# A change to a kernel

A Trainium2 kernel in raw Bass. Each change is traced through the code before it is run; then its result is given, and at the end why.

## The inputs

From the reference program:

~~~python
D_MODEL = 1024
BATCH = 1
SEQ = 512
DEPTH = 2
GRID_W = 64
CTX_LEN = 256
N_MIXERS = 4
HEAD_DIM = 64
ROPE_THETA = 10000.0
Q_BLOCK = 128
NORM_EPS = 1e-6
NEG_INF = -1e30
DA_HEADS = D_MODEL // (2 * HEAD_DIM)
DA_V_DIM = 2 * HEAD_DIM
SWA_HEADS = D_MODEL // HEAD_DIM
SWA_KV_HEADS = 4
SWA_WINDOW = 128
GA_HEADS = D_MODEL // HEAD_DIM
GA_KV_HEADS = 4
NA_HEADS = D_MODEL // HEAD_DIM
NA_ROWS = 8
NA_COLS = 16
N_GROUPS = 4
EXPERTS_PER_GROUP = 8
N_EXPERTS = N_GROUPS * EXPERTS_PER_GROUP
TOP_K = 2
D_EXPERT = D_MODEL // 2
MOE_BLOCK = 128
DEPTH_2 = 1
N_MIX_HEADS = D_MODEL // HEAD_DIM
HEADS_PER_MIXER = N_MIX_HEADS // 4
GROUP_WIDTH = HEADS_PER_MIXER * HEAD_DIM
MOBA_BLOCK = 256
MOBA_TOPK = 3
MLA_Q_RANK = D_MODEL // 4
MLA_KV_RANK = D_MODEL // 8
MLA_NOPE = HEAD_DIM
MLA_ROPE = HEAD_DIM // 2
MLA_V = HEAD_DIM
DILATED_BRANCHES = ((128, 1), (512, 4), (2048, 16))
SWA_KV_HEADS_2 = 2
SWA_KV_WIDTH = SWA_KV_HEADS_2 * HEAD_DIM
D_FF = 4 * D_MODEL
EPS = 1e-6
NEG = -1e30
def setup_inputs(seed=0):
    out = dict(first_inputs(seed))
    for name, value in second_inputs(seed + 1).items():
        if name != "x":
            out[name + "_2"] = value
    return out
def setup_inputs(seed=0):
    import zlib
    import numpy as np
    out = dict(_drawn_inputs(seed))
    spreads = {}
    factors = {'norm1_g': 5.55,
     'norm2_g': 3.397,
     'a_subln_g': 3.884,
     'b_sink': 8.0,
     'moe_router_g_b': 4.532,
     'moe_router_e_b': 7.262,
     'attn_norm_g_2': 2.968,
     'moba_q_g_2': 8.0,
     'moba_k_g_2': 8.0,
     'mla_qlat_g_2': 8.0,
     'mla_kvlat_g_2': 6.88,
     'mla_q_g_2': 8.0,
     'mla_k_g_2': 8.0,
     'dil_q_g_2': 8.0,
     'dil_k_g_2': 8.0,
     'swa_q_g_2': 8.0,
     'swa_k_g_2': 8.0,
     'group_out_g_2': 3.757,
     'mlp_norm_g_2': 3.669,
     'swa_sinks_2': 64.0}
    for name, (base, spread) in spreads.items():
        noise = np.random.default_rng([zlib.crc32(name.encode()), seed]).standard_normal(out[name].shape)
        drawn = base * np.exp(spread * noise) if base else spread * noise
        out[name] = jnp.asarray(drawn.astype(out[name].dtype))
    for name, factor in factors.items():
        out[name] = (out[name] * factor).astype(out[name].dtype)
    return out
~~~

## The kernel

This version passes the check below. Parts that the changes do not touch are left out, as marked.

~~~python
import math
from contextlib import ExitStack
import numpy as np
import concourse.bass as bass
from concourse import mybir
F32 = mybir.dt.float32
I32 = mybir.dt.int32
ALU = mybir.AluOpType
ACT = mybir.ActivationFunctionType
AX = mybir.AxisListType
P = 128
D = 1024
KD = D // P
SEQ, CTX = 512, 256
TX, TC = SEQ // P, CTX // P
NT = TX + TC
HD = 64
NH = D // HD
HALVES = (slice(0, HD), slice(HD, P))
NCHUNK = 512
# ... lines 21 to 117 left out
def bcast_rows(vec):
    return vec.partition_broadcast(P)
# ... lines 120 to 138 left out
def enter_layer_0(nc, e, h_t, q_t, k_t, v):
    tiles = list(range(NT))
    items = [(c, t) for c in range(6) for t in tiles]
    kind = lambda c, t: "value" if c >= 4 else "rope" if t >= TC else "plain"
# ... lines 143 to 147 left out
    after = [range(KD + (due[i - 1] if i else 0), KD + due[i]) for i in range(len(items))]
    place = {z: i for i, zs in enumerate(after) for z in zs}
    group_end = {place[KD * g + KD - 1]: g for g in range(1, groups)}
    ring, w_ring, stages = 3, 2, 3
    ahead = 4
    stats = [slice(0, 4), slice(4, NT)]
    with Phase(nc, "qkv0") as ph:
# ... lines 155 to 166 left out
        rope = ph.sb("rope", [P, 2, TX, HD])
# ... lines 168 to 175 left out
        names = ("vec_in g_in ones_in rope_in exp_done act_done step rest_done sq_done summed std_done "
                 "eps_done hat_done hat_turned hat_read slice_used quarter_done quarter_added group_done "
# ... lines 178 to 191 left out
        def _(sp):
# ... lines 193 to 221 left out
            def load_chunk(c):
                if c >= w_ring:
                    sp.wait_ge(s["mm_done"], NT * (c - w_ring + 1))
                for half in range(2):
                    load_half(c, half)
# ... lines 227 to 264 left out
            sp.dma_start(rope[:], e["c_axial"].rearrange("s (t p) d -> p s t d", p=P)).then_inc(
                s["rope_in"], 16)
# ... lines 267 to 271 left out
            todo += [(NT * (c - 1) - 1 if c >= w_ring else -1, 1, load_chunk, c) for c in range(1, 6)]
# ... lines 273 to 405 left out
        def _(dve):
# ... lines 407 to 415 left out
            v_.memset(eps[:], EPS).then_inc(s["eps_done"], 1)
# ... lines 417 to 440 left out
            def sums(part):
                for t in tiles[stats[part]]:
                    dve.wait_ge(s["sq_done"], t + 1)
                    link(v_.tensor_reduce(runs[:, t % 2], sq[:, t % 2].rearrange("p (a b) -> p a b", b=32),
                                          AX.X, ALU.add))
                    v_.tensor_reduce(ss[:, t:t + 1], runs[:, t % 2], AX.X, ALU.add).then_inc(
                        s["summed"], 1)
            def inverse_roots(part):
                dve.wait_ge(s["std_done"], part + 1)
# ... lines 450 to 495 left out
            dve.wait_ge(s["rope_in"], 16)
            j = 0
            for i, (c, t) in enumerate(items):
# ... lines 499 to 502 left out
                else:
# ... lines 504 to 510 left out
                    else:
                        rope_heads(dve, nc, link, dst, src, rope_tmp[:], rope[:, 0, t - TC, :],
                                   rope[:, 1, t - TC, :], 16).then_inc(s["acc_read"], 1)
# ... lines 514 to 518 left out
        def _(act):
            act.wait_ge(s["rest_done"], 1)
            nc.scalar.activation(expn[:], rest[:], ACT.Exp, scale=0.25).then_inc(s["exp_done"], 1)
            act.wait_ge(s["eps_done"], 1)
            def square(t):
                act.wait_ge(x_in[t // 2], 16)
                if t >= 2:
                    act.wait_ge(s["summed"], t - 1)
                nc.scalar.activation(sq[:, t % 2, :], e["res"][:, t, :], ACT.Square).then_inc(
                    s["sq_done"], 1)
            def root(part):
                cols = stats[part]
                act.wait_ge(s["summed"], cols.stop)
                nc.scalar.activation(std[:, cols], ss[:, cols], ACT.Sqrt, scale=1.0 / D,
                                     bias=eps[:]).then_inc(s["std_done"], 1)
# ... lines 534 to 573 left out
def diff_attention(nc, e, q_t, k_t, v, o):
# ... lines 575 to 580 left out
    with Phase(nc, "dif") as ph:
# ... lines 582 to 593 left out
        names = ("zeroed cleared lam_in lam_exp lam_done scored maxed exped combined turned_a turned_b read_a read_b "
# ... lines 595 to 611 left out
        def _(pe):
# ... lines 613 to 630 left out
            def turn_a(g):
                pe.wait_ge(s["combined"], g + 1)
# ... lines 633 to 664 left out
        def _(dve):
# ... lines 666 to 678 left out
            def combine(g):
                width = keys(g) * P
                mix = ratio[:, g % 2:g % 2 + 1]
                dve.wait_ge(s["exped"], 2 * g + 2)
                if g >= 4:
                    dve.wait_ge(s["out_read"], g - 3)
                if g >= 2:
                    dve.wait_ge(s["combined"], g - 1)
                link(nc.vector.reciprocal(inv[:, g % 4, :], total[:, g % 4, :]))
                link(nc.vector.scalar_tensor_tensor(mix, total[:, g % 4, 0:1], lam[:, 3:4],
                                                    inv[:, g % 4, 1:2], ALU.mult, ALU.mult))
                a, b = prob[:, g % 3, 0, 0:width], prob[:, g % 3, 1, 0:width]
                nc.vector.scalar_tensor_tensor(a, b, mix, a, ALU.mult, ALU.add).then_inc(
                    s["combined"], 1)
# ... lines 693 to 695 left out
            for g in range(n):
                combine(g)
# ... lines 698 to 701 left out
        def _(act):
            act.wait_ge(s["lam_done"], 1)
            nc.scalar.activation(lam[:, 0:2], lam[:, 0:2], ACT.Exp).then_inc(s["lam_exp"], 1)
            def exponential(g, m):
                width = keys(g) * P
                if g >= 4:
                    act.wait_ge(s["combined"], g - 3)
# ... lines 709 to 746 left out
def window_attention(nc, e, q_t, k_t, v, o_t):
# ... lines 748 to 766 left out
    with Phase(nc, "swa") as ph:
# ... lines 768 to 777 left out
        names = ("const_in scored masked sunk exped scaled turned read_t weighed out_read step")
# ... lines 779 to 781 left out
        def _(sp):
            sp.dma_start(sinks[:], bcast_rows(e["b_sink"][0])).then_inc(s["const_in"], 16)
            sp.dma_start(masks[:], e["c_band"].rearrange("b p n -> p b n")).then_inc(
                s["const_in"], 16)
            sp.dma_start(e["res"][:, 0, :], bcast_rows(e["final_g"])).then_inc(e["norm2_in"], 16)
            sp.dma_start(e["res"][:, 1, :], bcast_rows(e["attn_norm_g_2"][0])).then_inc(
# ... lines 788 to 840 left out
        def _(dve):
            link = Chain(dve, s["step"])
            v_ = nc.vector
            dve.wait_ge(s["const_in"], 32)
# ... lines 845 to 912 left out
def project_out(nc, e, name, o, tiles, heads, gain, gain_scale, w_dram, gate, norm_gain, shift_scale,
# ... lines 914 to 916 left out
    with Phase(nc, name) as ph:
        w = ph.sb("w", [P, 2, KD, NCHUNK])
        o_t = None if gain is None else ph.sb("o_t", [P, 2, KD, P])
        gates = ph.sb("gates", [P, len(vecs), D]) if vecs else None
# ... lines 921 to 941 left out
        names = ("vec_in g_in sq_done summed std_done eps_done o_done tp_done tp_read mm_done added n_vec_in "
                 "n_sq_done n_summed n_std_done h_done n_tp_done n_tp_read lg_done lg_read step")
# ... lines 944 to 950 left out
        def _(sp):
            if gain is not None:
                sp.dma_start(g[:, 0:gain.shape[0]], bcast_rows(gain)).then_inc(s["g_in"], 16)
# ... lines 954 to 959 left out
            for v in vecs:
                sp.dma_start(gates[:, v, :], bcast_rows(gate(v))).then_inc(s["vec_in"], 16)
            sp.dma_start(n_g[:], bcast_rows(norm_gain)).then_inc(s["n_vec_in"], 16)
            for v in vecs:
                shift, scale = shift_scale(v)
                sp.dma_start(add[:, v, :], bcast_rows(shift)).then_inc(s["n_vec_in"], 16)
                sp.dma_start(mul[:, v, :], bcast_rows(scale)).then_inc(s["n_vec_in"], 16)
            if router:
                for dst, src in [
                        (wr[:, :, 0:NG], e["moe_router_g"][layer].rearrange("(p k) n -> p k n", p=P)),
                        (wr[:, :, NG:], e["moe_router_e"][layer].rearrange("(p k) n -> p k n", p=P)),
                        (bias[:, 0:NG], bcast_rows(e["moe_router_g_b"][layer])),
                        (bias[:, NG:], bcast_rows(e["moe_router_e_b"][layer]))]:
# ... lines 973 to 977 left out
            if store is not None:
                for i, t in enumerate(tiles):
                    sp.wait_ge(s["h_done"], i + 1)
# ... lines 981 to 985 left out
        def _(act):
            def square_slices(i):
                if gain is None or i >= nt:
                    return
                if i >= 1:
                    act.wait_ge(s["summed"], i)
                nc.scalar.activation(sq[:], o[:, i, :], ACT.Square).then_inc(s["sq_done"], 1)
            def root_slices(i):
                if gain is None or i >= nt:
                    return
                act.wait_ge(s["summed"], i + 1)
                nc.scalar.activation(std[:, i, :], ss[:, i, :], ACT.Sqrt, scale=heads / D,
                                     bias=eps[:]).then_inc(s["std_done"], 1)
# ... lines 999 to 1005 left out
            def copy_h(i):
                for half in range(2):
                    act.wait_ge(s["n_tp_done"], 2 * i + half + 1)
# ... lines 1009 to 1024 left out
            act.wait_ge(s["eps_done"], 1)
# ... lines 1026 to 1043 left out
        def _(dve):
            link = Chain(dve, s["step"])
            v = nc.vector
            v.memset(eps[:], EPS).then_inc(s["eps_done"], 1)
            def scale_slices(i):
# ... lines 1049 to 1051 left out
                dve.wait_ge(s["sq_done"], i + 1)
                v.tensor_reduce(ss[:, i, :], sq[:].rearrange("p (h d) -> p h d", h=heads), AX.X,
                                ALU.add).then_inc(s["summed"], 1)
                dve.wait_ge(s["summed"], i + 1)
                rsqrt_mean(v, link, rstd[:, i, :], std[:, i, :], ss[:, i, :], tmp[:, i, :], heads / D,
                           lambda: dve.wait_ge(s["std_done"], i + 1), gain_scale)
# ... lines 1058 to 1066 left out
            def add_products(i):
                for c in range(2):
# ... lines 1069 to 1075 left out
                    link(v.tensor_tensor(part[:], acc[j % 3][:], gates[:, side(tiles[i]), cols],
# ... lines 1077 to 1079 left out
            def normalise_tile(i):
# ... lines 1081 to 1089 left out
                if i >= 2:
                    dve.wait_ge(s["n_tp_done"], 2 * (i - 1))
# ... lines 1092 to 1094 left out
                if not vecs:
                    v.scalar_tensor_tensor(out, e["res"][:, t, :], n_rstd[:, one], n_g[:], ALU.mult,
                                           ALU.mult).then_inc(s["h_done"], 1)
# ... lines 1098 to 1103 left out
                v.tensor_tensor(out, out, add[:, side(t), :].rearrange("p (q k) -> p k q", k=KD),
                                ALU.add).then_inc(s["h_done"], 1)
# ... lines 1106 to 1124 left out
        def _(pe):
# ... lines 1126 to 1150 left out
            def turn_h(i):
                pe.wait_ge(s["h_done"], i + 1)
                for half in range(2):
# ... lines 1154 to 1159 left out
                    tr.then_inc(s["n_tp_done"], 1)
# ... lines 1161 to 1186 left out
        before, iota, rowid, half, rev = (e[x] for x in ("before", "iota", "rowid", "half", "rev"))
# ... lines 1188 to 1281 left out
    ring[name][b] = ring[scope].enter_context(
        nc.sbuf_tensor(f"moe{ring['layer']}_{name}{b}", shape, F32, side="right"))
# ... lines 1284 to 1291 left out
        ring[name] = ring["second"].enter_context(
            nc.sbuf_tensor(f"moe{ring['layer']}_last_{name}", shape, dt, side="right"))
# ... lines 1294 to 1331 left out
def load_chunk(sp, ring, w, widths, c):
    n0 = sum(widths[:c])
    part = w.rearrange("(k p) n -> p k n", p=P)[:, :, n0:n0 + widths[c]]
    sp.dma_start(next_chunks(ring, widths)[c], part).then_inc(ring["next_in"][c], 16)
def enter_1_loads(e, ring, sp):
    (mul, add), (gates, rest) = ([x[:, i] for i in range(2)] for x in next_vectors(ring))
    sp.dma_start(rest[:, 0, :], bcast_rows(e["norm1_g"][1])).then_inc(ring["vec_in"][0], 16)
    for x in range(2):
        shift, scale = norm_vectors(e, 1, 0)(x)
        sp.dma_start(mul[:, x, :], bcast_rows(scale)).then_inc(ring["vec_in"][x], 16)
        sp.dma_start(add[:, x, :], bcast_rows(shift)).then_inc(ring["vec_in"][x], 16)
        if x == 0:
            load_chunk(sp, ring, e["b_w_qkv"][0], [NCHUNK] * 3, 0)
def enter_2_loads(e, ring, sp):
    load_chunk(sp, ring, e["w_in_2"][0], IN2_WIDTHS, 0)
# ... lines 1347 to 1351 left out
def experts(nc, e, layer, tiles, r, ring, head, next_loads):
# ... lines 1353 to 1361 left out
    with Phase(nc, f"moe{layer}") as ph:
# ... lines 1363 to 1394 left out
        ys, gates = tail[:, 0:2, :], tail[:, 2, :]
        part = [gate[0][:], up[0][:]]
        names = ("y_free cleared idx_done turned_x read_x gated upped expd hid_done indexed landed "
                 "turned_h read_h downed y_done step x_step x_tables_done x_slots_done x_read x_ready "
                 "idx_l_done turned_l read_l hits_done y_l_done part_done gates_in ys_in")
# ... lines 1400 to 1410 left out
        def _(sp):
# ... lines 1412 to 1429 left out
            sp.dma_start(gates, bcast_rows(mod_part(e, layer, 5)(0))).then_inc(s["gates_in"], 16)
# ... lines 1431 to 1628 left out
        def _(dve):
# ... lines 1630 to 1753 left out
            dve.wait_ge(s["gates_in"], 16)
# ... lines 1755 to 1763 left out
            link(v.tensor_tensor(ys[:, 0, :], ys[:, 0, :], gates, ALU.mult))
            link(v.tensor_tensor(res, res, ys[:, 0, :], ALU.add))
def mod_part(e, layer, part):
    return lambda v: e["mod_dram"][v, (layer * 6 + part) * D:(layer * 6 + part + 1) * D]
def norm_vectors(e, layer, part):
    return lambda v: (mod_part(e, layer, part)(v), mod_part(e, layer, part + 1)(v))
def routing_tables(nc, stack, scope, layer, nt):
    nb = NE + max_extra(nt)
    new = lambda name, shape, dt=F32, stack=scope: stack.enter_context(
        nc.sbuf_tensor(f"r_{name}{layer}", shape, dt))
    return dict(weight=new("weight", [P, 2, NT], F32, stack), index=new("index", [P, 2, nb + 2], I32),
                expert=new("expert", [1, nb - NE], I32), count=new("count", [1, 1], I32),
                hot=new("hot", [P, 2, nt, NE]), code=new("code", [P, 2, nt]),
                rank=new("rank", [P, 2, nt]), held=new("held", [P, NE]), tg=new("tg", [P, nt, NG]),
                gap=new("gap", [P, nt]))
def layer_0(nc, e, stack):
    tiles = list(range(NT))
    sb = nc.sbuf_tensor
    logits_scope = ExitStack()
    r = routing_tables(nc, stack, logits_scope, 0, NT)
    logits = logits_scope.enter_context(sb("a_logits", [P, NT, NG + NE], F32))
    with sb("a_buffer", [P, NT * D], F32) as buffer:
        h_t = buffer[:].rearrange("p (k n) -> p k n", k=KD)
        o = buffer[:].rearrange("p (t d) -> p t d", t=NT)
        with sb("a_q", [P, 8, NT * P], F32) as q_t, sb("a_k", [P, 8, NT * P], F32) as k_t, \
                sb("a_v", [P, NT, D], F32) as v:
            enter_layer_0(nc, e, h_t, q_t, k_t, v)
            diff_attention(nc, e, q_t, k_t, v, o)
        ring = weight_ring(nc, 0, tiles)
        add_first_slot(nc, ring)
        project_out(nc, e, "out0", o, tiles, 8, e["a_subln_g"][0], 1.0 - LAM_INIT, e["a_w_o"][0],
                    mod_part(e, 0, 2), e["norm2_g"][0], norm_vectors(e, 0, 3), store=e["h_dram"],
                    router=(0, logits), ring=ring)
    add_other_slots(nc, ring)
    with ring["scope"]:
        route(nc, e, 0, tiles, logits, r, ring)
        experts(nc, e, 0, tiles, r, ring, TC, enter_1_loads)
    logits_scope.close()
    return r, ring
def enter_layer_1(nc, e, r, ring, h_t, q_t, k_t, v_t):
    tiles = [*range(TC, NT), *range(TC)]
    items = [(i, c) for i, t in enumerate(tiles) for c in ([0, 1, 2] if t >= TC else [2])]
    first = [next(j for j, it in enumerate(items) if it[0] == i) for i in range(NT)] + [len(items)]
    side = lambda t: 0 if t >= TC else 1
    with Phase(nc, "qkv1") as ph:
        w = next_chunks(ring, [NCHUNK] * 3)
        (mul, add), (gates, rest) = ([x[:, i] for i in range(2)] for x in next_vectors(ring))
        g = rest[:, 0, :]
        rope = ph.sb("rope", [P, 2, TX, HD])
        stage = ph.sb("stage", [P, 3, 8, HD])
        rope_tmp = ph.sb("rope_tmp", [P, 8, HD])
        ys = ph.sb("ys", [P, 2, D])
        h, sq = (ph.sb(x, [P, D]) for x in ("h", "sq"))
        runs, eps = ph.sb("runs", [P, 32]), ph.sb("eps", [P, 1])
        ss, std, rstd, tmp = (ph.sb(x, [P, NT]) for x in ("ss", "std", "rstd", "tmp"))
        acc = [ph.ps(f"acc{i}", [P, NCHUNK]) for i in range(3)]
        tp = [ph.ps(f"tp{i}", [P, 4, P]) for i in range(2)]
        n_tp = [ph.ps(f"n_tp{i}", [P, 4, P]) for i in range(2)]
        names = ("gates_in rope_in y_in combined sq_done summed std_done eps_done h_done n_tp_done "
                 "n_tp_read mm_done acc_read tp_done tp_read step")
        s = {x: ph.sem(x) for x in names.split()}
        block = ph.block()
        @block.gpsimd
        def _(pool):
            scatter_last(nc, e, ring)
        @block.sync
# ... lines 1830 to 1843 stand in the diff
        @block.scalar
        def _(act):
            def square_and_root(i):
                if i >= 1:
                    act.wait_ge(s["combined"], i)
                    act.wait_ge(s["summed"], i)
                nc.scalar.activation(sq[:], e["res"][:, tiles[i], :], ACT.Square).then_inc(
                    s["sq_done"], 1)
                act.wait_ge(s["summed"], i + 1)
                nc.scalar.activation(std[:, i:i + 1], ss[:, i:i + 1], ACT.Sqrt, scale=1.0 / D,
                                     bias=eps[:]).then_inc(s["std_done"], 1)
            def copy_h(i):
                t = tiles[i]
                for half in range(2):
                    act.wait_ge(s["n_tp_done"], 2 * i + half + 1)
                    nc.scalar.copy(h_t[:, 4 * half:4 * half + 4, t * P:(t + 1) * P],
                                   n_tp[half][:]).then_inc(s["n_tp_read"], 1)
            def copy_heads(j):
                i, c = items[j]
                t = tiles[i]
                act.wait_ge(s["tp_done"], j + 1)
                if c == 2:
                    nc.scalar.copy(k_t[:, :, t * P:(t + 1) * P], tp[j % 2][:]).then_inc(
                        s["tp_read"], 1)
                else:
                    cols = slice((t - TC) * P, (t - TC + 1) * P)
                    nc.scalar.activation(q_t[:, 4 * c:4 * c + 4, cols], tp[j % 2][:], ACT.Copy,
                                         scale=-0.125).then_inc(s["tp_read"], 1)
            act.wait_ge(s["eps_done"], 1)
            square_and_root(0)
            copy_h(0)
            for j in range(len(items) + 1):
                i = items[j][0] if j < len(items) else NT
                last = j < len(items) and j == first[i + 1] - 1
                if i + 1 < NT and j == min(first[i] + 1, first[i + 1] - 1):
                    square_and_root(i + 1)
                if last and i + 1 < NT:
                    copy_h(i + 1)
                if j >= 1:
                    copy_heads(j - 1)
        @block.vector
        def _(dve):
            v = nc.vector
            link = Chain(dve, s["step"])
            v.memset(eps[:], EPS).then_inc(s["eps_done"], 1)
            def combine(i):
                t = tiles[i]
                res, a, b = e["res"][:, t, :], ys[:, 0, :], ys[:, 1, :]
                dve.wait_ge(s["y_in"], 16 * i)
                link(v.tensor_scalar(a, a, r["weight"][:, 0, t:t + 1], None, ALU.mult))
                link(v.scalar_tensor_tensor(a, b, r["weight"][:, 1, t:t + 1], a, ALU.mult, ALU.add))
                link(v.tensor_tensor(a, a, gates[:, side(t), :], ALU.mult))
                v.tensor_tensor(res, res, a, ALU.add).then_inc(s["combined"], 1)
            def norm(i):
                t, one = tiles[i], slice(i, i + 1)
                x = side(t)
                if i in (0, TX):
                    dve.wait_ge(ring["vec_in"][x], 16 * (3 - x))
                    link(v.scalar_tensor_tensor(mul[:, x, :], mul[:, x, :], 1.0, g, ALU.add, ALU.mult))
                dve.wait_ge(s["sq_done"], i + 1)
                link(v.tensor_reduce(runs[:], sq[:].rearrange("p (a b) -> p a b", b=32), AX.X,
                                     ALU.add))
                v.tensor_reduce(ss[:, one], runs[:], AX.X, ALU.add).then_inc(s["summed"], 1)
                dve.wait_ge(s["summed"], i + 1)
                rsqrt_mean(v, link, rstd[:, one], std[:, one], ss[:, one], tmp[:, one], 1.0 / D,
                           lambda: dve.wait_ge(s["std_done"], i + 1))
                if i:
                    dve.wait_ge(s["n_tp_done"], 2 * i)
                link(v.scalar_tensor_tensor(h[:], e["res"][:, t, :], rstd[:, one],
                                            mul[:, side(t), :], ALU.mult, ALU.mult))
                v.tensor_tensor(h[:], h[:], add[:, side(t), :], ALU.add).then_inc(s["h_done"], 1)
            def rotate(j):
                i, c = items[j]
                t = tiles[i]
                dve.wait_ge(s["mm_done"], j + 1)
                if j >= 3:
                    dve.wait_ge(s["tp_done"], j - 2)
                dst = stage[:, j % 3, :, :]
                src = acc[j % 3][:].rearrange("p (h d) -> p h d", d=HD)
                if t >= TC:
                    cos, sin = rope[:, 0, t - TC, :], rope[:, 1, t - TC, :]
                if c < 2:
                    rope_heads(dve, nc, link, dst, src, rope_tmp[:], cos, sin, 16).then_inc(
                        s["acc_read"], 1)
                    return
                twice = dst.rearrange("p (g c) d -> p g c d", c=2)
                one, keys = twice[:, :, 0, :], src[:, 0:4, :]
                if t < TC:
                    link(v.tensor_copy(one, keys))
                else:
                    link(rope_heads(dve, nc, link, one, keys, rope_tmp[:, 0:4, :], cos, sin, 16))
# ... lines 1935 to 1948 stand in the diff
        @block.tensor
        def _(pe):
            def turn_h(i):
                pe.wait_ge(s["h_done"], i + 1)
                for half in range(2):
                    if i >= 1:
                        pe.wait_ge(s["n_tp_read"], 2 * i - 1 + half)
                    for q in range(4):
                        k = 4 * half + q
                        tr = nc.tensor.transpose(n_tp[half][:, q, :], h[:, k * P:(k + 1) * P],
                                                 e["ident"][:])
                    tr.then_inc(s["n_tp_done"], 1)
            def turn_heads_of(j):
                pe.wait_ge(s["acc_read"], j + 1)
                if j >= 2:
                    pe.wait_ge(s["tp_read"], j - 1)
                for q in range(4):
                    tr = nc.tensor.transpose(
                        tp[j % 2][:, q, :],
                        stage[:, j % 3, 2 * q:2 * q + 2, :].rearrange("p a d -> p (a d)"),
                        e["ident"][:])
                tr.then_inc(s["tp_done"], 1)
            turn_h(0)
            for j, (i, c) in enumerate(items):
                t = tiles[i]
                if i == 0:
                    pe.wait_ge(ring["next_in"][c], 16)
                if j == first[i]:
                    pe.wait_ge(s["n_tp_read"], 2 * i + 2)
                if j >= 3:
                    pe.wait_ge(s["acc_read"], j - 2)
                for k in range(KD):
                    mm = nc.tensor.matmul(acc[j % 3][:], h_t[:, k, t * P:(t + 1) * P], w[c][:, k, :],
                                          start=(k == 0), stop=(k == KD - 1))
                mm.then_inc(s["mm_done"], 1)
                if j == first[i + 1] - 1 and i + 1 < NT:
                    turn_h(i + 1)
                if j >= 1:
                    turn_heads_of(j - 1)
            turn_heads_of(len(items) - 1)
def layer_1(nc, e, stack, last_r, last_ring):
    stream = list(range(TC, NT))
    sb = nc.sbuf_tensor
    logits_scope = ExitStack()
    r = routing_tables(nc, stack, logits_scope, 1, TX)
    logits = logits_scope.enter_context(sb("b_logits", [P, TX, NG + NE], F32))
    with sb("b_buffer", [P, NT * D], F32) as buffer:
        h_t = buffer[:].rearrange("p (k n) -> p k n", k=KD)
        o = buffer[:, 0:TX * D].rearrange("p (k n) -> p k n", k=KD)
        with sb("b_q", [P, 8, SEQ], F32) as q_t, sb("b_k", [P, 4, NT * P], F32) as k_t, \
                sb("b_v", [P, NT, 4 * HD], F32) as v:
            with last_ring["first"], last_ring["second"]:
                enter_layer_1(nc, e, last_r, last_ring, h_t, q_t, k_t, v)
            e["norm2_in"] = nc.alloc_semaphore("norm2_in")
            window_attention(nc, e, q_t, k_t, v, o)
        ring = weight_ring(nc, 1, stream)
        add_first_slot(nc, ring)
        project_out(nc, e, "out1", o, stream, None, None, 1.0, e["b_w_o"][0], mod_part(e, 1, 2),
# ... lines 2007 to 2014 left out
IN2_WIDTHS = [NCHUNK] * 4 + [QKV2 - 4 * NCHUNK]
# ... lines 2016 to 2020 left out
VALUES2 = (512, 1696, 2336)
QK = 96
def heads_of(ap, width):
    return ap.rearrange("p t (h d) -> p t h d", d=width)
def over(ap, n):
    return ap.unsqueeze(3).broadcast_to([*ap.shape, n])
def gain_over(ap, t, h):
    return ap.unsqueeze(1).unsqueeze(1).broadcast_to([ap.shape[0], t, h, ap.shape[1]])
def enter_block_2(nc, e, r, ring, buffer, hh, mq, mk, mv):
    chunks = [(n0, min(NCHUNK, QKV2 - n0)) for n0 in range(0, QKV2, NCHUNK)]
    n_chunks = len(chunks)
    ys = buffer[:, 0:2 * D].rearrange("p (a d) -> p a d", a=2)
    h, gates = buffer[:, 2 * D:3 * D], buffer[:, 3 * D:4 * D]
    with Phase(nc, "in2") as ph:
        w = next_chunks(ring, IN2_WIDTHS)
        gf, g = e["res"][:, 0, :], e["res"][:, 1, :]
        h_tile = ph.sb("h_tile", [P, KD, P])
        sq = ph.sb("sq", [P, QKV2])
        runs = ph.sb("runs", [P, 32])
        n_ss, n_std, n_rstd, n_tmp = (ph.sb(x, [P, 2, TX]) for x in ("n_ss", "n_std", "n_rstd", "n_tmp"))
        ss, std, rstd, tmp = (ph.sb(x, [P, TX, 24]) for x in ("ss", "std", "rstd", "tmp"))
        gains, lat_g = ph.sb("gains", [P, 6, HD]), ph.sb("lat_g", [P, 384])
        eps = ph.sb("eps", [P, 1])
        w_uq, w_ukv = ph.sb("w_uq", [P, 2, 4 * QK]), ph.sb("w_ukv", [P, 4 * P])
        lat_t = ph.sb("lat_t", [P, 3, P])
        tp = [ph.ps(f"tp{i}", [P, 4, P]) for i in range(2)]
        acc = [ph.ps(f"acc{i}", [P, NCHUNK]) for i in range(3)]
        lat_tp, pq, pkv = ph.ps("lat_tp", [P, 3, P]), ph.ps("pq", [P, 4 * QK]), ph.ps("pkv", [P, 4 * P])
        names = ("gates_in const_in latent_in y_in combined finaled h_done sq_done summed std_done "
                 "eps_done tp_done tp_read mm_done hh_read lat_done lat_tp_done lat_t_done q_done "
                 "kv_done q_read kv_read step")
        s = {x: ph.sem(x) for x in names.split()}
        loaded = ring["next_in"]
        block = ph.block()
        order = [("final", 0), ("norm", 0)]
        for i in range(TX + 1):
            if i >= 1:
                order.append(("heads", i - 1))
            if i + 1 < TX:
                order += [("final", i + 1), ("norm", i + 1)]
        place = {x: n for n, x in enumerate(order)}
        roots = {}
        count = 0
        for x in order:
            count += 3 if x[0] == "heads" else 1
            roots[x] = count
        @block.gpsimd
        def _(pool):
            scatter_last(nc, e, ring)
        @block.sync
        def _(sp):
            src = e["y_dram"].rearrange("(a t p) d -> t p a d", a=2, p=P)
            load_chunk(sp, ring, e["w_in_2"][0], IN2_WIDTHS, 1)
# ... lines 2074 to 2081 stand in the diff
                sp.dma_start(lat_g[:, c0 - 768:c0 - 768 + width],
                             bcast_rows(e["small"][name])).then_inc(s["const_in"], 16)
# ... lines 2084 to 2089 stand in the diff
        @block.scalar
        def _(act):
            def square(kind, i, src):
                n = place[kind, i]
                if n:
                    act.wait_ge(s["summed"], n)
                nc.scalar.activation(sq[:, 0:src.shape[1]], src, ACT.Square).then_inc(s["sq_done"], 1)
            def root(kind, i, dst, src, width):
                act.wait_ge(s["summed"], place[kind, i] + 1)
                nc.scalar.activation(dst, src, ACT.Sqrt, scale=1.0 / width, bias=eps[:]).then_inc(
                    s["std_done"], 1)
            def final(i):
                if i >= 1:
                    act.wait_ge(s["combined"], i)
                square("final", i, e["res"][:, TC + i, :])
                root("final", i, n_std[:, 0, i:i + 1], n_ss[:, 0, i:i + 1], D)
            def norm(i):
                act.wait_ge(s["finaled"], i + 1)
                square("norm", i, e["res"][:, TC + i, :])
                root("norm", i, n_std[:, 1, i:i + 1], n_ss[:, 1, i:i + 1], D)
            def heads(i):
                act.wait_ge(s["hh_read"], n_chunks * (i + 1))
                square("heads", i, hh[:, i, :])
                root("heads", i, std[:, i, 0:22], ss[:, i, 0:22], HD)
                for j, (_, _, width) in enumerate(LATENTS):
                    root("heads", i, std[:, i, 22 + j:23 + j], ss[:, i, 22 + j:23 + j], width)
            def copy_h(i):
                for half in range(2):
                    act.wait_ge(s["tp_done"], 2 * i + half + 1)
                    if i >= 1:
                        act.wait_ge(s["mm_done"], n_chunks * i)
                    nc.scalar.copy(h_tile[:, 4 * half:4 * half + 4, :], tp[half][:]).then_inc(
                        s["tp_read"], 1)
            def copy_hh(i, c):
                n0, width = chunks[c]
                j = i * n_chunks + c
                act.wait_ge(s["mm_done"], j + 1)
                nc.scalar.copy(hh[:, i, n0:n0 + width], acc[j % 3][:, 0:width]).then_inc(s["hh_read"], 1)
            def copy_latents(i):
                act.wait_ge(s["lat_tp_done"], i + 1)
                if i >= 1:
                    act.wait_ge(s["kv_done"], i)
                nc.scalar.copy(lat_t[:], lat_tp[:]).then_inc(s["lat_t_done"], 1)
            def copy_mq(i):
                act.wait_ge(s["q_done"], i + 1)
                nc.scalar.copy(mq[:, i, :, :].rearrange("p h d -> p (h d)"), pq[:]).then_inc(
                    s["q_read"], 1)
            act.wait_ge(s["eps_done"], 1)
            final(0)
            norm(0)
            copy_h(0)
            for i in range(TX + 1):
                if i >= 1:
# ... lines 2143 to 2163 left out
        def _(dve):
            v = nc.vector
            link = Chain(dve, s["step"])
            v.memset(eps[:], EPS).then_inc(s["eps_done"], 1)
            def combine(i):
                res = e["res"][:, TC + i, :]
                a, b = ys[:, 0, :], ys[:, 1, :]
                dve.wait_ge(s["y_in"], 16 * i)
                link(v.tensor_scalar(a, a, r["weight"][:, 0, i:i + 1], None, ALU.mult))
                link(v.scalar_tensor_tensor(a, b, r["weight"][:, 1, i:i + 1], a, ALU.mult, ALU.add))
                link(v.tensor_tensor(a, a, gates, ALU.mult))
                v.tensor_tensor(res, res, a, ALU.add).then_inc(s["combined"], 1)
            def inverse_root(kind, i):
                z, one = (0 if kind == "final" else 1), slice(i, i + 1)
                dve.wait_ge(s["sq_done"], place[kind, i] + 1)
                link(v.tensor_reduce(runs[:], sq[:, 0:D].rearrange("p (a b) -> p a b", b=32), AX.X,
                                     ALU.add))
                v.tensor_reduce(n_ss[:, z, one], runs[:], AX.X, ALU.add).then_inc(s["summed"], 1)
                dve.wait_ge(s["summed"], place[kind, i] + 1)
                rsqrt_mean(v, link, n_rstd[:, z, one], n_std[:, z, one], n_ss[:, z, one],
                           n_tmp[:, z, one], 1.0 / D,
                           lambda: dve.wait_ge(s["std_done"], roots[kind, i]))
            def norms(i):
                res, one = e["res"][:, TC + i, :], slice(i, i + 1)
                inverse_root("final", i)
                v.scalar_tensor_tensor(res, res, n_rstd[:, 0, one], gf, ALU.mult,
                                       ALU.mult).then_inc(s["finaled"], 1)
                inverse_root("norm", i)
                if i >= 1:
                    dve.wait_ge(s["tp_done"], 2 * i)
                v.scalar_tensor_tensor(h, res, n_rstd[:, 1, one], g, ALU.mult,
                                       ALU.mult).then_inc(s["h_done"], 1)
            def heads(i):
                dve.wait_ge(s["sq_done"], place["heads", i] + 1)
                h0 = 0
                for c0, n in RUNS2:
                    link(v.tensor_reduce(ss[:, i, h0:h0 + n],
                                         sq[:, c0:c0 + n * HD].rearrange("p (h d) -> p h d", d=HD),
                                         AX.X, ALU.add))
                    h0 += n
                link(v.tensor_reduce(ss[:, i, 22:23], sq[:, 768:1024], AX.X, ALU.add))
                v.tensor_reduce(ss[:, i, 23:24], sq[:, 1024:1152], AX.X, ALU.add).then_inc(
                    s["summed"], 1)
                dve.wait_ge(s["std_done"], roots["heads", i])
                for j, (_, c0, width) in enumerate(LATENTS):
                    col = slice(22 + j, 23 + j)
                    rsqrt_mean(v, link, rstd[:, i, col], std[:, i, col], ss[:, i, col], tmp[:, i, col],
                               1.0 / width)
                    x = hh[:, i, c0:c0 + width]
                    v.scalar_tensor_tensor(x, x, rstd[:, i, col],
                                           lat_g[:, c0 - 768:c0 - 768 + width], ALU.mult,
                                           ALU.mult).then_inc(s["lat_done"], 1)
                rsqrt_mean(v, link, rstd[:, i, 0:22], std[:, i, 0:22], ss[:, i, 0:22],
                           tmp[:, i, 0:22], 1.0 / HD)
                h0 = 0
                for c0, n in RUNS2:
                    x = hh[:, i, c0:c0 + n * HD].rearrange("p (h d) -> p h d", d=HD)
                    link(v.tensor_tensor(x, x, inner(rstd[:, i, h0:h0 + n], HD), ALU.mult))
                    h0 += n
                for j, (_, c0, n) in enumerate(GAINS2):
                    x = hh[:, i, c0:c0 + n * HD].rearrange("p (h d) -> p h d", d=HD)
                    link(v.tensor_tensor(x, x, middle(gains[:, j, :], n), ALU.mult))
            def keys_and_values(i):
                dve.wait_ge(s["kv_done"], i + 1)
                both = pkv[:].rearrange("p (h d) -> p h d", d=P)
                link(v.tensor_copy(mk[:, i, :, 0:HD], both[:, :, 0:HD]))
                link(v.tensor_copy(mk[:, i, :, HD:QK],
                                   middle(hh[:, i, ROPE_COLS[0]:sum(ROPE_COLS)], 4)))
                v.tensor_copy(mv[:, i, :, :], both[:, :, HD:P]).then_inc(s["kv_read"], 1)
# ... lines 2233 to 2240 stand in the diff
                    combine(i + 1)
                    norms(i + 1)
                if i >= 1:
                    keys_and_values(i - 1)
        @block.tensor
        def _(pe):
            def turn_h(i):
                pe.wait_ge(s["h_done"], i + 1)
                for half in range(2):
                    if i >= 1:
                        pe.wait_ge(s["tp_read"], 2 * i - 1 + half)
                    for q in range(4):
                        k = 4 * half + q
                        tr = nc.tensor.transpose(tp[half][:, q, :], h[:, k * P:(k + 1) * P],
                                                 e["ident"][:])
                    tr.then_inc(s["tp_done"], 1)
            def products(i, c):
                n0, width = chunks[c]
                j = i * n_chunks + c
                if i == 0:
                    pe.wait_ge(loaded[c], 16)
                if c == 0:
                    pe.wait_ge(s["tp_read"], 2 * i + 2)
                if j >= 3:
                    pe.wait_ge(s["hh_read"], j - 2)
                for k in range(KD):
                    mm = nc.tensor.matmul(acc[j % 3][:, 0:width], h_tile[:, k, :],
                                          w[c][:, k, :], start=(k == 0),
                                          stop=(k == KD - 1))
                mm.then_inc(s["mm_done"], 1)
            def turn_latents(i):
                pe.wait_ge(s["lat_done"], 2 * i + 2)
                if i >= 1:
                    pe.wait_ge(s["lat_t_done"], i)
                for k in range(3):
                    tr = nc.tensor.transpose(lat_tp[:, k, :], hh[:, i, 768 + k * P:768 + (k + 1) * P],
                                             e["ident"][:])
                tr.then_inc(s["lat_tp_done"], 1)
            def expand_latents(i):
                pe.wait_ge(s["lat_t_done"], i + 1)
                if i == 0:
                    pe.wait_ge(s["latent_in"], 32)
                else:
                    pe.wait_ge(s["q_read"], i)
                    pe.wait_ge(s["kv_read"], i)
                for k in range(2):
                    mm = nc.tensor.matmul(pq[:], lat_t[:, k, :], w_uq[:, k, :], start=(k == 0),
                                          stop=(k == 1))
                mm.then_inc(s["q_done"], 1)
                nc.tensor.matmul(pkv[:], lat_t[:, 2, :], w_ukv[:], start=True,
                                 stop=True).then_inc(s["kv_done"], 1)
            turn_h(0)
            for i in range(TX + 1):
# ... lines 2294 to 2306 left out
def turn_heads(nc, e, hh, mq, mk, q_t, k_t):
    with Phase(nc, "turn2") as ph:
# ... lines 2309 to 2316 left out
        names = "const_in sq_done summed std_done eps_done ready dk_done tp_done tp_read step"
# ... lines 2318 to 2321 left out
        for which, (a, c, d) in enumerate([(0, 1184, 1952), (256, 1440, None)]):
# ... lines 2323 to 2332 left out
        for which, m in enumerate([mq, mk]):
# ... lines 2334 to 2337 left out
        def _(sp):
            sp.dma_start(gains[:, 0, :], bcast_rows(e["small"]["mla_q_g_2"])).then_inc(s["const_in"], 16)
            sp.dma_start(gains[:, 1, :], bcast_rows(e["small"]["mla_k_g_2"])).then_inc(s["const_in"], 16)
            sp.dma_start(line[:], e["c_line"].rearrange("s (t p) d -> p s t d", p=P)).then_inc(
                s["const_in"], 16)
        @block.scalar
        def _(act):
            for j, m in enumerate([mq, mk]):
                nc.scalar.activation(sq[:, j], m[:], ACT.Square).then_inc(s["sq_done"], 1)
            act.wait_ge(s["eps_done"], 1)
            act.wait_ge(s["summed"], 2)
            nc.scalar.activation(std[:], ss[:], ACT.Sqrt, scale=1.0 / QK, bias=eps[:]).then_inc(
                s["std_done"], 1)
# ... lines 2351 to 2356 left out
        def _(dve):
            v = nc.vector
            link = Chain(dve, s["step"])
            v.memset(eps[:], EPS).then_inc(s["eps_done"], 1)
# ... lines 2361 to 2363 left out
            for j in range(2):
                dve.wait_ge(s["sq_done"], j + 1)
                v.tensor_reduce(ss[:, j], sq[:, j], AX.X, ALU.add).then_inc(s["summed"], 1)
            dve.wait_ge(s["const_in"], 48)
            dve.wait_ge(s["std_done"], 1)
# ... lines 2369 to 2395 left out
def causal_attention(nc, e, q_t, k_t, hh, mv, o):
# ... lines 2397 to 2417 left out
    with Phase(nc, "att2") as ph:
# ... lines 2419 to 2432 left out
        def _(sp):
            sp.dma_start(sinks[:, 0:12], bcast_rows(e["c_neg"])).then_inc(s["sinks_in"], 16)
            sp.dma_start(sinks[:, 12:16], bcast_rows(e["small"]["swa_sinks_2"])).then_inc(
# ... lines 2436 to 2567 left out
        ring, groups = MLP_RING, MLP_GROUPS
# ... lines 2569 to 2675 left out
_INS = ["x", "c", "ctx", "c_ctx", "mod_w", "mod_b", "norm1_g", "norm2_g", "a_w_qkv", "a_w_o",
        "a_lam", "a_subln_g", "b_w_qkv", "b_w_o", "b_sink", "moe_router_g", "moe_router_g_b",
        "moe_router_e", "moe_router_e_b", "moe_w_gate", "moe_w_up", "moe_w_down", "final_g",
        "attn_norm_g_2", "w_in_2", "mla_w_uq_2", "mla_w_ukv_2", "group_out_g_2", "w_o_2",
# ... lines 2680 to 2703 left out
~~~

## The check

Each version is built for the chip and then run in the instruction-level simulator with its race detector on. The run must end, and the outputs must be finite and agree with the reference within bounds. A version can fail by a data race, a semaphore race, a deadlock, NaN or inf, wrong values, a read of memory that it has not written, or a refusal by the build. The simulator fills memory that was never written with NaN and refuses most reads of bytes that still belong to an earlier tile. The race detector takes semaphore waits and drains, with what follows from them, as order. Queue order serves between TensorE's matmuls and transposes, except in the row-tile case below; on another engine it does not order a compute instruction's write after an earlier compute instruction's read, whatever the distance. It also counts as data races, when nothing orders them, two engines on one PSUM bank and 32-partition quadrant, reads included; two matmuls from different row tiles of one tiling mode into one bank and quadrant; and two Pool instructions in which different Q7 cores both read or both write the same 16 partitions, the cores being counted from each operand's start partition. A wait on an engine's compute instruction covers its earlier compute instructions. Most reads of SBUF or PSUM bytes last written under another tensor's name are refused, padding included.

## Change 1, to the kernel above

~~~diff
--- before.py
+++ after.py
@@ -1830,14 +1830,13 @@
         def _(sp):
             src = e["y_dram"].rearrange("(a t p) d -> t p a d", a=2, p=P)
             load_chunk(sp, ring, e["b_w_qkv"][0], [NCHUNK] * 3, 1)
+            sp.dma_start(rope[:], e["c_axial"].rearrange("s (t p) d -> p s t d", p=P)).then_inc(
+                s["rope_in"], 16)
             sp.wait_ge(ring["last_out"], 16)
             sp.dma_start(ys[:], src[tiles[1]]).then_inc(s["y_in"], 16)
+            sp.dma_start(gates[:, 0, :], bcast_rows(mod_part(e, 0, 5)(0))).then_inc(s["gates_in"], 16)
             load_chunk(sp, ring, e["b_w_qkv"][0], [NCHUNK] * 3, 2)
-            for x in range(2):
-                sp.dma_start(gates[:, x, :], bcast_rows(mod_part(e, 0, 5)(x))).then_inc(
-                    s["gates_in"], 16)
-            sp.dma_start(rope[:], e["c_axial"].rearrange("s (t p) d -> p s t d", p=P)).then_inc(
-                s["rope_in"], 16)
+            sp.dma_start(gates[:, 1, :], bcast_rows(mod_part(e, 0, 5)(1))).then_inc(s["gates_in"], 16)
             for i in range(2, NT):
                 sp.wait_ge(s["combined"], i - 1)
                 sp.dma_start(ys[:], src[tiles[i]]).then_inc(s["y_in"], 16)
@@ -1935,14 +1934,19 @@
                 link(v.tensor_copy(twice[:, :, 1, :], one))
                 v.tensor_copy(v_t[:, t, :], acc[j % 3][:, 4 * HD:8 * HD]).then_inc(s["acc_read"], 1)
             norm(0)
-            dve.wait_ge(s["gates_in"], 32)
-            dve.wait_ge(s["rope_in"], 16)
             for i in range(NT):
                 mine = list(range(first[i], first[i + 1]))
+                if i == 0:
+                    dve.wait_ge(s["gates_in"], 16)
+                    combine(1)
+                    dve.wait_ge(s["rope_in"], 16)
+                if i == 1:
+                    dve.wait_ge(s["gates_in"], 32)
                 if len(mine) > 1:
                     rotate(mine[0])
                 if i + 1 < NT:
-                    combine(i + 1)
+                    if i:
+                        combine(i + 1)
                     norm(i + 1)
                 for j in (mine[1:] if len(mine) > 1 else mine):
                     rotate(j)
@@ -2074,8 +2078,7 @@
             sp.wait_ge(ring["last_out"], 16)
             sp.dma_start(ys, src[TC + 1]).then_inc(s["y_in"], 16)
             sp.dma_start(gates, bcast_rows(mod_part(e, 1, 5)(0))).then_inc(s["gates_in"], 16)
-            for c in range(2, n_chunks):
-                load_chunk(sp, ring, e["w_in_2"][0], IN2_WIDTHS, c)
+            load_chunk(sp, ring, e["w_in_2"][0], IN2_WIDTHS, 2)
             for j, (name, _, _) in enumerate(GAINS2):
                 sp.dma_start(gains[:, j, :], bcast_rows(e["small"][name])).then_inc(s["const_in"], 16)
             for name, c0, width in LATENTS:
@@ -2084,6 +2087,8 @@
             sp.dma_start(w_uq[:], e["mla_w_uq_2"][0].rearrange("(k p) n -> p k n", p=P)).then_inc(
                 s["latent_in"], 16)
             sp.dma_start(w_ukv[:], e["mla_w_ukv_2"][0]).then_inc(s["latent_in"], 16)
+            for c in range(3, n_chunks):
+                load_chunk(sp, ring, e["w_in_2"][0], IN2_WIDTHS, c)
             for i in range(2, TX):
                 sp.wait_ge(s["combined"], i - 1)
                 sp.dma_start(ys, src[TC + i]).then_inc(s["y_in"], 16)
@@ -2233,8 +2238,9 @@
             dve.wait_ge(e["norm2_in"], 32)
             norms(0)
             dve.wait_ge(s["gates_in"], 16)
-            dve.wait_ge(s["const_in"], 16 * 8)
             for i in range(TX + 1):
+                if i == 1:
+                    dve.wait_ge(s["const_in"], 16 * 8)
                 if i >= 1:
                     heads(i - 1)
                 if i + 1 < TX:
~~~

### Trace

1. The diff, hunk by hunk.
- Hunk 1 (`enter_layer_1`, sync): the `rope` load moves ahead of `sp.wait_ge(ring["last_out"], 16)`. The two `gates` loads are split around chunk 2, and both still add 16 to `s["gates_in"]`.
- Hunk 2 (`enter_layer_1`, vector): the waits `gates_in` 32 and `rope_in` 16 before the loop are replaced by `gates_in` 16, `combine(1)`, `rope_in` 16 at i=0, and `gates_in` 32 at i=1. `combine(i + 1)` remains in its old place for i ≥ 1.
- Hunks 3 and 4 (`enter_block_2`, sync): only chunk 2 loads early; chunks 3 and 4 follow `w_ukv`.
- Hunk 5 (`enter_block_2`, vector): the `const_in` 128 wait moves to i=1, ahead of `heads(0)`.

2. Hunk 1, `rope`. Is it safe to write before `last_out`? `rope = ph.sb("rope", [P, 2, TX, HD])` is this phase's own buffer, 2·4·64·4 = 2048 bytes per partition. `scatter_last(nc, e, ring)` takes the ring, and the ring's `first` and `second` parts are still held by `with last_ring["first"], last_ring["second"]` around the call, so a new allocation does not lie on those parts. The body of `scatter_last` is left out. `rope_in` has one increment of 16 and one wait of 16, so only the full count of that one DMA meets it.

3. Hunk 1, `ys` and `gates`. Both are issued after the `last_out` wait, as before the change. The first `y_in` DMA brings 16 for `tiles[1]`. Sync waits `combined` ≥ i−1 before the DMA for `tiles[i]`, so one `ys` load is in flight at a time: i=2 waits for 1, i=5 waits for 4. `combine(1)` waits `y_in` 16, `combine(2)` 32 and `combine(5)` 80. Each count can be met only by finished loads, because the next load is issued after the preceding combine.

4. Hunk 2, order of work. `tiles` = [2,3,4,5,0,1], `first` = [0,3,6,9,12,13,14]. At i=0 the vector engine runs `combine(1)`, `rotate(0)`, `norm(1)`, `rotate(1)`, `rotate(2)`. Could bringing `combine(1)` forward starve another engine? It waits for `y_in` 16 and `gates_in` 16, both increments coming from sync, which at that point has waited only on `last_out`. It needs nothing from TensorE or ScalarE. ScalarE's `square_and_root(1)` waits `combined` ≥ 1 and `summed` ≥ 1, and both come. No cycle appears.

At i=1: `combine(2)`, `norm(2)`, once each. At i=5, `i + 1 < NT` is false. Combines 1 to 5 each run once and in order, so the `combined` counts match `sp.wait_ge(s["combined"], i - 1)`.

5. Hunk 2, which half of `gates` each combine reads. `gates[:, side(t), :]`: `tiles[1]` = 3 gives side 0, and so do `tiles[2]` and `tiles[3]`; `tiles[4]` = 0 gives side 1. `combine(4)` runs at i=3, behind the 32 wait at i=1. The full 32 covers both halves. `rope` is first read in `rotate(0)`, after `rope_in` 16.

6. Hunk 2, the wait of 16. Does `dve.wait_ge(s["gates_in"], 16)` mean that `gates[:, 0, :]` has landed? The increments of `gates_in` are these two:
`sp.dma_start(gates[:, 0, :], ...).then_inc(s["gates_in"], 16)`
`sp.dma_start(gates[:, 1, :], ...).then_inc(s["gates_in"], 16)`
Between them sync runs only `load_chunk(..., 2)`, which issues one DMA and waits for nothing. Sync therefore issues the second gate load without the first being complete, and no line makes it wait on the vector engine or on `gates_in`.

The Trainium skill, on why a DMA increments its semaphore by 16, says that the count is made of separate increments by up to 16 engines that finish independently, and that when two DMAs in flight share one semaphore, a wait for the first one's total can pass before it has fully landed because the second one's early completions fill the count. For example, 12 increments from load 0 and 4 from load 1 give 16 while partitions of `gates[:, 0, :]` are still unwritten.

7. Could the chunk load between the two close this? Chunk 2 is 8·512·4 = 16 KiB per partition against 4 KiB for a gate row, so it spaces them in time. The skill's DMA page says that completion is not FIFO per issuing engine, and that nothing orders DMAs across the 16 engines. Spacing on the queue is not a closing line. Before the change the sole wait was for 32, the total of both, which no mixture could fake. The new 16 is a wait that different increments can meet. The consequence is that `link(v.tensor_tensor(a, a, gates[:, side(t), :], ALU.mult))` in `combine(1)` reads `gates[:, 0, :]` without proof that its write is done.

8. Hunks 3 and 4. `loaded = ring["next_in"]` has one semaphore per chunk; TensorE waits `loaded[c]` 16 at i=0. `IN2_WIDTHS` has five entries, so `n_chunks` is 5 if `QKV2` lies between 2049 and 2560, consistent with the last width. Chunks 0 (loaded earlier), 1, 2, 3 and 4 are each loaded once. Sync waits on `combined` only after all of them, so TensorE gets every chunk. `latent_in` 32 is the total of its two loads.

9. Hunk 5. `const_in` counts six gains plus two latent gains, 8·16 = 128, a full total. The readers, `gains[:, j, :]` and `lat_g`, stand in `heads`, first called at i=1 after the moved wait. At i=0 only `combine(1)` and `norms(1)` run; they read `ys`, `gates`, `gf` and `g`, covered by `y_in`, `gates_in` (one load, 16) and `norm2_in` 32. This hunk is sound.

10. Weighing. The reordered loads and the later `const_in` wait hold, with no deadlock and no new operand form. The one fault is the partial wait of 16 on `gates_in`, which has two DMAs outstanding. It is structural, since no printed line orders the second increment after the wait. The unordered gate read is its consequence and is met afterwards, so the forecast is a semaphore race on `gates_in` in `enter_layer_1`.

Verdict before the run: it fails with a semaphore race (chance of passing: 6 in 100).

### Result

The version failed with a semaphore race.

~~~text
SemaphoreRace: DVE (I-8801) waits for semaphore $100 qkv1_gates_in >= 16, which can be met by SP (I-8681) (incremented it to 16) and also by SP (I-8683) (incremented it to 32): on hardware the wait may pass after either.
~~~

## Trying a fix

Step 6 already found this: the vector engine's new wait for `qkv1_gates_in >= 16` (I-8801) can be met by sync's I-8681, which brings 16, or I-8683, which brings 32. Each gate load needs its own semaphore, which keeps both loads in place and adds no stall on sync.

~~~diff
--- before.py
+++ after.py
@@ -1820,5 +1820,5 @@
         tp = [ph.ps(f"tp{i}", [P, 4, P]) for i in range(2)]
         n_tp = [ph.ps(f"n_tp{i}", [P, 4, P]) for i in range(2)]
-        names = ("gates_in rope_in y_in combined sq_done summed std_done eps_done h_done n_tp_done "
+        names = ("gates_in ctx_gates_in rope_in y_in combined sq_done summed std_done eps_done h_done n_tp_done "
                  "n_tp_read mm_done acc_read tp_done tp_read step")
         s = {x: ph.sem(x) for x in names.split()}
@@ -1837,5 +1837,5 @@
             sp.dma_start(gates[:, 0, :], bcast_rows(mod_part(e, 0, 5)(0))).then_inc(s["gates_in"], 16)
             load_chunk(sp, ring, e["b_w_qkv"][0], [NCHUNK] * 3, 2)
-            sp.dma_start(gates[:, 1, :], bcast_rows(mod_part(e, 0, 5)(1))).then_inc(s["gates_in"], 16)
+            sp.dma_start(gates[:, 1, :], bcast_rows(mod_part(e, 0, 5)(1))).then_inc(s["ctx_gates_in"], 16)
             for i in range(2, NT):
                 sp.wait_ge(s["combined"], i - 1)
@@ -1942,5 +1942,5 @@
                     dve.wait_ge(s["rope_in"], 16)
                 if i == 1:
-                    dve.wait_ge(s["gates_in"], 32)
+                    dve.wait_ge(s["ctx_gates_in"], 16)
                 if len(mine) > 1:
                     rotate(mine[0])
~~~

Now `gates_in` and `ctx_gates_in` each receive one load of 16 and have one wait of 16, so neither wait can be met by the other load. `combine(4)`, the first reader of half 1, runs at i=3, after the wait at i=1. The phase takes one more semaphore, a small risk. A fault hidden behind the first remains possible, but the other moved loads keep full-count waits. Chance of passing: 90 in 100.

The patched version passed the check.

The run confirms that no wait in the patched version, which was not run on a chip, draws a race in the simulator. The patch cures the fault: each gate load has its own semaphore and full-count wait. It costs one more semaphore and gives up none of the change's reordering. The moved `rope` load and the later `const_in` wait passed only together with the rest.

## Why change 1 failed

An increment that a wait did not count is safe when it is ordered after the wait, or after the increments that the wait counted; the second gate load's was neither. Before the change, the vector engine's only wait on `gates_in` was for 32, the total of both loads.

The result could be wrong on a chip: the Trainium skill's DMA page reports stale partitions observed on trn2 where two DMAs in flight shared a semaphore. `combine(1)` could then multiply by unwritten parts of `gates[:, 0, :]`.

The trace in hindsight. The forecast was right. Steps 6 and 7 decided it and hold: two loads outstanding on `gates_in`, a wait for 16, and queue spacing rejected as an order.

Step 2 left the body of `scatter_last` unseen, and step 8 inferred five chunks from `IN2_WIDTHS`. The patched version keeps the moved `rope` load, the late chunks 3 and 4 and the later `const_in` wait, so its pass eases those doubts as far as the simulator goes.

To carry over. When a wait for the total of several DMAs on one semaphore is split into an earlier partial wait, check whether the later DMA is ordered after that wait or after the earlier DMA's completion; if it is neither, give each load its own semaphore or add that order.
